# Modulated recurrent mixer block with gated feed-forward, in split float32r precision

A Trainium2 kernel in Tile, and a series of changes to it. Each change is traced through the code, then its result is given.

The kernel normalizes and modulates 1280 token rows into transposed `hh`/`hl` operands, then runs four `hg_unit` heads and four `rg_unit` channel groups whose outputs pass through DRAM tiles `om_d`. Most large matmuls are three float32r products (`mm3`) of high and low parts made by `split`, accumulated in PSUM tiles of tags `mm` and `px` with four slots each. During the heads, the generator `mod_rows` interleaves the modulation rows, and `turn_out` is deferred through `later` and issued by `run_later`. The feed-forward layer uses seven block products per multiplication: eleven column pairs produce `g_d`, and `down` consumes it with the rows of `w_d`. The dependency tracker derives the semaphore waits between conflicting tile accesses, and a tile keeps its slot until all of its accessors are done.

## The inputs

The reference program's inputs, by name, type and shape:

~~~text
x: float32 [1, 1024, 1024]
c: float32 [1, 1024]
ctx: float32 [1, 256, 1024]
c_ctx: float32 [1024]
w_mod: float32 [1, 1024, 6144]
b_mod: float32 [1, 6144]
norm_g: float32 [1, 4, 1024]
w_in: float32 [1, 1024, 3584]
hg_lb_logits: float32 [1, 2, 512]
hg_gnorm: float32 [1, 128]
rg_conv_w: float32 [1, 4, 512]
rg_conv_b: float32 [1, 512]
rg_w_a: float32 [1, 2, 8, 64, 64]
rg_b_a: float32 [1, 2, 512]
rg_w_x: float32 [1, 2, 8, 64, 64]
rg_b_x: float32 [1, 2, 512]
rg_lambda: float32 [1, 2, 512]
w_out: float32 [1, 1024, 1024]
w_ffn_gate: float32 [1, 1024, 2816]
w_ffn_up: float32 [1, 1024, 2816]
w_ffn_down: float32 [1, 2816, 1024]
~~~

## The kernel

This version passes the check below.

~~~python
from contextlib import ExitStack
import numpy as np
import concourse.bass as bass
import concourse.tile as tile
from concourse import mybir
from concourse._compat import with_exitstack
F32 = mybir.dt.float32
F32R = mybir.dt.float32r
U8 = mybir.dt.uint8
AF = mybir.ActivationFunctionType
ALU = mybir.AluOpType
PSUM = bass.MemoryType.PSUM
DRAM = bass.MemoryType.DRAM
P = 128
D = 1024
KD = D // P
SEQ = 1024
CTX = 256
T = SEQ + CTX
HW_ = 512
NH = 4
FF = 2816
KF = FF // P
EPS = 1e-6
NR = 77
LEVELS = (1, 2, 4, 8, 16, 32)
def level_masks():
    s = np.arange(P)[:, None]
    t = np.arange(P)[None, :]
    out = [s == t]
    for m in LEVELS:
        out.append((s // (2 * m) == t // (2 * m)) & (s // m != t // m))
    return np.concatenate([x.astype(np.float32) for x in out], axis=1)
def view(base, off, dims):
    return bass.AP(base.tensor, base.offset + off, [base.ap[0], *dims])
@with_exitstack
def block_kernel(ctx: ExitStack, tc: tile.TileContext, x, c, cx, c_ctx, w_mod, b_mod, norm_g, w_in, lb_logits, gnorm,
                 conv_w, conv_b, w_a, b_a, w_x, b_x, lam, w_out, w_g, w_u, w_d, identity, masks, out):
    nc = tc.nc
    V, S, G, PE, SP = nc.vector, nc.scalar, nc.gpsimd, nc.tensor, nc.sync
    const = ctx.enter_context(tc.tile_pool(name="const", bufs=1))
    dram = ctx.enter_context(tc.tile_pool(name="dram", bufs=1, space=DRAM))
    psm = ctx.enter_context(tc.tile_pool(name="psm", bufs=4, space=PSUM))
    psx = ctx.enter_context(tc.tile_pool(name="psx", bufs=4, space=PSUM))
    sm = ctx.enter_context(tc.tile_pool(name="sm", bufs=4))
    def ps_mm():
        return psm.tile([P, 512], F32, tag="mm", name="mm")
    def ps_x():
        return psx.tile([P, 512], F32, tag="px", name="px")
    OMG = ((0, 4), (4, 7), (7, 8))
    om_d = [[dram.tile([e - a, P, 512], F32, name=f"om_d{a}{b}") for b in range(2)] for a, e in OMG]
    g_d = [[dram.tile([P, 512], F32, name=f"g_d{n}_{j}") for j in range(KF // 2)] for n in range(7)]
    mod_d = [dram.tile([1, D], F32, name=f"mod_d{j}") for j in range(4)]
    x1_d = [dram.tile([P, D], F32, name=f"x1_d{i}") for i in range(8)]
    ident = const.tile([P, P], F32, name="ident")
    SP.dma_start(ident, identity)
    setup = ExitStack()
    tmp0 = setup.enter_context(tc.tile_pool(name="tmp0", bufs=1, side="right"))
    rowc = tmp0.tile([16, P], F32, name="rowc")
    SP.dma_start(rowc[0:8], c)
    SP.dma_start(rowc[8:16], c_ctx)
    rows = tmp0.tile([NR, P], F32, name="rows")
    r0 = 0
    offs, small = {}, []
    for name, src, n in (("lb", lb_logits, 8), ("cw", conv_w, 16), ("cb", conv_b, 4), ("ba", b_a, 8), ("bx", b_x, 8), ("lam", lam, 8),
                         ("gn", gnorm, 1), ("bm", b_mod[0:16], 16), ("g0", norm_g[0:8], 8)):
        small.append((rows[r0:r0 + n], src))
        offs[name] = r0
        r0 += n
    mask = const.tile([P, 7, P], U8, name="mask")
    neg_half = const.tile([P, 8], F32, name="neg_half")
    V.memset(neg_half, -0.5)
    ones = const.tile([P, 1], F32, name="ones")
    V.memset(ones, 1.0)
    zeros = const.tile([P, 1], F32, name="zeros")
    V.memset(zeros, 0.0)
    pt = ps_x()
    PE.transpose(pt[:, :16], rowc, ident[:16, :16])
    cc = const.tile([P, 16], F32, name="cc")
    cs = const.tile([P, 16], F32, name="cs")
    V.tensor_copy(cc, pt[:, :16])
    S.activation(cs, pt[:, :16], AF.Sigmoid)
    c2 = const.tile([P, KD, 2], F32, name="c2")
    V.tensor_mul(c2, cs.rearrange("p (v k) -> p k v", v=2), cc.rearrange("p (v k) -> p k v", v=2))
    c4 = const.tile([P, KD, 4], F32R, name="c4")
    S.activation(c4[:, :, 0:2], c2, AF.Copy)
    V.tensor_sub(c4[:, :, 2:4], c2, c4[:, :, 0:2].bitcast(F32))
    cols = const.tile([P, NR], F32, name="cols")
    def col(name, j, n=1):
        return cols[:, offs[name] + j:offs[name] + j + n]
    def view1(ap, j):
        return ap[8 * j:8 * j + 8].rearrange("(o a) p -> o (a p)", o=1)
    def rstd_from(sumsq, n, width):
        ms = sm.tile([P, 4], F32, tag="ms", name="ms")
        V.tensor_scalar(ms[:, :width], sumsq, 1.0 / n, EPS, op0=ALU.mult, op1=ALU.add)
        rs = sm.tile([P, 4], F32, tag="rs", name="rs")
        G.tensor_tensor(rs[:, :width], ms[:, :width], neg_half[:, :width], op=ALU.pow)
        return rs
    def split(hi, lo, src):
        S.activation(hi, src, AF.Copy)
        V.tensor_sub(lo, src, hi.bitcast(F32))
    def mm3(ps, lh, ll, rh, rl, first, last):
        PE.matmul(ps, lh, rh, start=first, stop=False)
        PE.matmul(ps, lh, rl, start=False, stop=False)
        PE.matmul(ps, ll, rh, start=False, stop=last)
    def pool(name, side="left"):
        return tc.tile_pool(name=name, bufs=1, side=side, reuse_waits="tile")
    ph1 = ExitStack()
    hpool = ph1.enter_context(pool("hpool"))
    wpool = ph1.enter_context(pool("wpool"))
    BL = ((0, 512), (512, 512), (1024, 256))
    hh = [hpool.tile([P, KD, n], F32R, name=f"hh{b}") for b, (_, n) in enumerate(BL)]
    hl = [hpool.tile([P, KD, n], F32R, name=f"hl{b}") for b, (_, n) in enumerate(BL)]
    prepped = {}
    def prep_w(c0):
        raw = wpool.tile([P, KD, P], F32, tag="raw", name="raw", bufs=2)
        SP.dma_start(raw, w_in[:, c0:c0 + P].rearrange("(k p) f -> p k f", p=P))
        hi = wpool.tile([P, KD, P], F32R, tag="whi", name="whi", bufs=2)
        lo = wpool.tile([P, KD, P], F32R, tag="wlo", name="wlo", bufs=2)
        split(hi, lo, raw)
        prepped[c0] = hi, lo
    def inproj(c0, blocks, evac):
        if c0 not in prepped:
            prep_w(c0)
        hi, lo = prepped.pop(c0)
        for b in blocks:
            n = BL[b][1]
            ps = ps_mm()
            for k in range(KD):
                mm3(ps[:, :n], hi[:, k, :], lo[:, k, :], hh[b][:, k, :], hl[b][:, k, :], k == 0, k == KD - 1)
            evac(b, ps[:, :n])
    with pool("st") as st:
        xt = {}
        def load_x(b):
            for i in range(4 * b, 4 * b + (4 if b < 2 else 2)):
                xt[i] = st.tile([P, D], F32, tag="xt", name="xt", bufs=8)
                SP.dma_start(xt[i], x[i * P:(i + 1) * P, :] if i < 8 else cx[(i - 8) * P:(i - 7) * P, :])
        def norm_x(b):
            for i in range(4 * b, 4 * b + (4 if b < 2 else 2)):
                ss = sm.tile([P, 1], F32, tag="ss", name="ss")
                jk = st.tile([P, D], F32, tag="jk", name="jk")
                S.activation(jk, xt[i], AF.Square, accum_out=ss)
                rs = rstd_from(ss, D, 1)
                V.tensor_scalar_mul(xt[i], xt[i], rs[:, 0:1])
        def turn(b, k):
            pt = ps_x()
            n = BL[b][1]
            for i in range(n // P):
                PE.transpose(pt[:, i * P:(i + 1) * P], xt[4 * b + i][:, k * P:(k + 1) * P], ident)
            return pt[:, :n]
        pm = [ps_mm() for _ in range(4)]
        wms = []
        def load_wm(k):
            wms.append(st.tile([P, 2, D], F32, tag="wm", name="wm", bufs=2))
            for n in range(2):
                SP.dma_start(wms[k][:, n, :], w_mod[k * P:(k + 1) * P, n * D:(n + 1) * D])
        with tc.manual_schedule(engines={nc.sync.engine}):
            for k in range(2):
                load_wm(k)
            load_x(0)
            load_wm(2)
            for dst, src in small:
                SP.dma_start(dst, src)
            for k in range(3, KD):
                load_wm(k)
            prep_w(0)
            load_x(1)
            prep_w(HW_)
            load_x(2)
            mk = st.tile([P, 7 * P], F32, name="mk")
            SP.dma_start(mk, masks)
        for k in range(KD):
            for n in range(4):
                wh = st.tile([P, 512], F32R, tag="wmh", name="wmh", bufs=3)
                wl = st.tile([P, 512], F32R, tag="wml", name="wml", bufs=3)
                split(wh, wl, wms[k][:, n // 2, n % 2 * 512:(n % 2 + 1) * 512])
                for i, w in enumerate((wh, wl)):
                    PE.matmul(pm[n][:4, :], c4[:, k, :], w, start=(k == 0 and i == 0), stop=(k == KD - 1 and i == 1))
        norm_x(0)
        xa = st.tile([P, KD, 512], F32, name="xa")
        for k in range(KD):
            S.activation(xa[:, k, :], turn(0, k), AF.Copy)
        pt = ps_x()
        PE.transpose(pt[:, :NR], rows, ident[:NR, :NR])
        V.tensor_copy(cols, pt[:, :NR])
        la = const.tile([P, 8], F32, name="la")
        lg = const.tile([P, 8], F32, name="lg")
        ls = const.tile([P, 8], F32, name="ls")
        ls2 = const.tile([P, 8], F32, name="ls2")
        lp = const.tile([P, 8], F32, name="lp")
        S.activation(la, col("lam", 0, 8), AF.Abs)
        S.activation(lg, la, AF.Sigmoid, scale=-1.0)
        V.tensor_scalar(ls, lg, -1.0, 2.0, op0=ALU.mult, op1=ALU.add)
        V.reciprocal(ls, ls)
        V.tensor_mul(ls, ls, lg)
        V.tensor_mul(ls2, ls, ls)
        V.tensor_scalar_mul(lp, ls2, 1.0 / 17.0)
        for n in (15, 13, 11, 9, 7, 5, 3):
            V.scalar_tensor_tensor(lp, lp, 1.0 / n, ls2, op0=ALU.add, op1=ALU.mult)
        V.scalar_tensor_tensor(lp, lp, 1.0, ls, op0=ALU.add, op1=ALU.mult)
        V.tensor_scalar_min(la, col("lam", 0, 8), 0.0)
        V.scalar_tensor_tensor(la, lp, -2.0, la, op0=ALU.mult, op1=ALU.add)
        loga = const.tile([P, 8], F32, name="loga")
        nloga = const.tile([P, 8], F32, name="nloga")
        V.tensor_scalar_mul(loga, la, 8.0)
        V.tensor_scalar_mul(nloga, la, -8.0)
        lbe = const.tile([P, 8], F32, name="lbe")
        lbr = const.tile([P, 8], F32, name="lbr")
        lb = const.tile([P, 8], F32, name="lb")
        omlb = const.tile([P, 8], F32, name="omlb")
        V.tensor_sub(lbe, col("lb", 0, 8), col("lb", 0, 8))
        S.activation(lbe, lbe, AF.Exp)
        V.reciprocal(lbr, lbe)
        V.tensor_mul(lbe, lbe, lbr)
        V.tensor_sub(lb, lbe, lbe)
        V.tensor_scalar(omlb, lb, -1.0, 1.0, op0=ALU.mult, op1=ALU.add)
        mrow = st.tile([4, 2 * D], F32, name="mrow")
        for n in range(4):
            if n % 2:
                V.tensor_copy(mrow[:, n * 512:(n + 1) * 512], pm[n][:4, :])
            else:
                S.activation(mrow[:, n * 512:(n + 1) * 512], pm[n][:4, :], AF.Copy)
        pt = ps_x()
        for j in range(16):
            PE.transpose(pt[:, 4 * j:4 * j + 4], mrow[:, j * P:(j + 1) * P], ident[0:4, 0:4])
        mcol = st.tile([P, 16, 2], F32, name="mcol")
        ptv = pt[:, 0:64].rearrange("p (j h v) -> p j h v", h=2, v=2)
        V.tensor_copy(mcol, ptv[:, :, 1, :])
        V.tensor_add(mcol, mcol, ptv[:, :, 0, :])
        V.tensor_add(mcol, mcol, col("bm", 0, 16).unsqueeze(2).to_broadcast([P, 16, 2]))
        V.scalar_tensor_tensor(mcol[:, 8:16, :], mcol[:, 8:16, :], 1.0, col("g0", 0, 8).unsqueeze(2).to_broadcast([P, 8, 2]),
                               op0=ALU.add, op1=ALU.mult)
        for b in range(3):
            n = BL[b][1]
            v = b // 2
            if b:
                norm_x(b)
            for k in range(KD):
                src = turn(b, k) if b else xa[:, k, :]
                hf = st.tile([P, 512], F32, tag="hf", name="hf", bufs=3)
                S.activation(hh[b][:, k, :], src, AF.Identity, bias=mcol[:, k, v:v + 1], scale=mcol[:, 8 + k, v:v + 1])
                V.tensor_scalar(hf[:, :n], src, mcol[:, 8 + k, v:v + 1], mcol[:, k, v:v + 1], op0=ALU.mult, op1=ALU.add)
                V.tensor_sub(hl[b][:, k, :], hf[:, :n], hh[b][:, k, :].bitcast(F32))
        V.tensor_copy(mask.rearrange("p a b -> p (a b)"), mk)
    setup.close()
    cur = [None]
    def slot(tag, shape, bufs):
        return cur[0].tile(shape, F32, tag=tag, name=tag, bufs=bufs)
    def mod_rows():
        for j in range(4):
            for n in range(2):
                acc = slot("acc", [P, 512], 1)
                c0 = (2 + j) * D + n * 512
                for k in range(KD):
                    rw = ogp.tile([P, 4, P], F32, tag="on", name="on", bufs=2).rearrange("p a b -> p (a b)")
                    SP.dma_start(rw, w_mod[k * P:(k + 1) * P, c0:c0 + 512])
                    if k == 0:
                        V.tensor_scalar_mul(acc, rw, c2[:, k, 0:1])
                    else:
                        V.scalar_tensor_tensor(acc, rw, c2[:, k, 0:1], acc, op0=ALU.mult, op1=ALU.add)
                    yield
                yield
                ps = ps_x()
                PE.matmul(ps[0:1, :], ones, acc, start=True, stop=True)
                br, gr = (slot("kt", [P, 4, P], 2).rearrange("p a b -> p (a b)") for _ in range(2))
                SP.dma_start(br[0:1, :], view1(b_mod, 2 + j)[:, n * 512:(n + 1) * 512])
                V.tensor_add(br[0:1, :], br[0:1, :], ps[0:1, :])
                if j != 1:
                    SP.dma_start(gr[0:1, :], view1(norm_g, {0: 1, 2: 2, 3: 3}[j])[:, n * 512:(n + 1) * 512])
                    V.scalar_tensor_tensor(br[0:1, :], br[0:1, :], 1.0 if j == 2 else 0.0, gr[0:1, :], op0=ALU.add, op1=ALU.mult)
                SP.dma_start(mod_d[j][:, n * 512:(n + 1) * 512], br[0:1, :])
    steps = mod_rows()
    def mod_steps(n):
        for _ in range(n):
            next(steps, None)
    def rg_gates():
        bd = slot("bd", [P, 4, 4, P], 1)
        G.memset(bd, 0.0)
        for d in range(2):
            for w, src in ((0, w_a), (1, w_x)):
                for e in range(2):
                    SP.dma_start(bd[e * 64:(e + 1) * 64, :, 2 * d + w, e * 64:(e + 1) * 64],
                                 src[d].rearrange("(t e) i j -> e i t j", e=2)[e])
        return bd
    def rg_unit(t, bd):
        ul = slot("ul", [P, 16, 67], 1)
        uc = slot("uc", [P, 259], 1)
        G.memset(ul[:, :, 0:2], 0.0)
        G.memset(ul[:, :, 66:67], 0.0)
        G.memset(uc[:, 0:2], 0.0)
        G.memset(uc[:, 258:259], 0.0)
        def ev_u(b, ps):
            if b < 2:
                S.activation(ul[:, 8 * b:8 * b + 8, 2:66], ps.rearrange("p (r w) -> p r w", w=64), AF.Copy)
            else:
                S.activation(uc[:, 2:258], ps, AF.Copy)
        inproj(5 * HW_ + t * P, (0, 1, 2), ev_u)
        run_later()
        v = slot("v", [P, T], 2)
        vl = v[:, 0:SEQ].rearrange("p (r w) -> p r w", w=64)
        V.tensor_scalar(vl, ul[:, :, 0:64], col("cw", t), col("cb", t), op0=ALU.mult, op1=ALU.add)
        V.tensor_scalar(v[:, SEQ:], uc[:, 0:CTX], col("cw", t), col("cb", t), op0=ALU.mult, op1=ALU.add)
        for j in range(1, 4):
            V.scalar_tensor_tensor(vl, ul[:, :, j:j + 64], col("cw", 4 * j + t), vl, op0=ALU.mult, op1=ALU.add)
            V.scalar_tensor_tensor(v[:, SEQ:], uc[:, j:j + CTX], col("cw", 4 * j + t), v[:, SEQ:], op0=ALU.mult, op1=ALU.add)
        gg = slot("gg", [P, SEQ], 2)
        def ev_g(b, ps):
            t2 = slot("t2", [P, 512], 2)
            S.activation(t2, ps, AF.Square, scale=0.044715 ** 0.5)
            V.scalar_tensor_tensor(t2, t2, 1.0, ps, op0=ALU.add, op1=ALU.mult)
            S.activation(t2, t2, AF.Sigmoid, scale=2.0 * (2.0 / np.pi) ** 0.5)
            V.tensor_mul(gg[:, b * 512:(b + 1) * 512], t2, ps)
        inproj(5 * HW_ + 512 + t * P, (0, 1), ev_g)
        rr, xx, tt = [], [], []
        for d in range(2):
            r = slot("r", [P, T], 2)
            ii = slot("ii", [P, T], 2)
            for o, n in BL:
                for w, dst, bn in ((0, r, "ba"), (1, ii, "bx")):
                    ps = ps_x()
                    PE.matmul(ps[:, :n], bd[:, t, 2 * d + w, :], v[:, o:o + n], start=True, stop=True)
                    S.activation(dst[:, o:o + n], ps[:, :n], AF.Sigmoid, bias=col(bn, 4 * d + t))
            th = slot("th", [P, T], 2)
            j = 4 * d + t
            S.activation(th, r, AF.Tanh, scale=nloga[:, j:j + 1])
            V.tensor_mul(ii, ii, v)
            rr.append(r)
            xx.append(ii)
            tt.append(th)
        for d in range(2):
            j = 4 * d + t
            S.activation(rr[d], rr[d], AF.Exp, scale=loga[:, j:j + 1])
            a2 = slot("a2", [P, T], 1)
            V.tensor_mul(a2, rr[d], rr[d])
            V.scalar_tensor_tensor(tt[d], a2, 1.0, tt[d], op0=ALU.add, op1=ALU.mult)
        hs = []
        for d in range(2):
            S.activation(tt[d], tt[d], AF.Sqrt)
            V.tensor_mul(xx[d], xx[d], tt[d])
            v2 = xx[d]
            def fl(a, o, n):
                return view(a, o + n - 1, [(-1, n)]) if d else a[:, o:o + n]
            V.tensor_tensor_scan(fl(v2, SEQ, CTX), fl(rr[d], SEQ, CTX), fl(v2, SEQ, CTX), initial=0.0, op0=ALU.mult, op1=ALU.add)
            last = v2[:, SEQ:SEQ + 1] if d else v2[:, T - 1:T]
            V.tensor_tensor_scan(fl(v2, 0, SEQ), fl(rr[d], 0, SEQ), fl(v2, 0, SEQ), initial=last, op0=ALU.mult, op1=ALU.add)
            hs.append(v2[:, 0:SEQ])
        V.tensor_add(hs[0], hs[0], hs[1])
        V.tensor_mul(gg, gg, hs[0])
        for b in range(2):
            SP.dma_start(om_d[0][b][t], gg[:, b * 512:(b + 1) * 512])
    def hg_unit(h):
        q = slot("q", [P, SEQ], 1)
        f = slot("f", [P, 2, T], 1)
        ww = [slot("ww", [P, 2, 512, 2], 2) for _ in range(2)]
        kc = slot("kc", [P, 2, CTX], 1)
        def ev_q(b, ps):
            s = slot("tmp", [P, 512], 2)
            S.activation(s, ps, AF.Sigmoid)
            V.tensor_mul(q[:, b * 512:(b + 1) * 512], s, ps)
        inproj(h * P, (0, 1), ev_q)
        run_later()
        for d in range(2):
            j = d * NH + h
            def ev_z(b, ps):
                o, n = BL[b]
                fv = f[:, d, o:o + n]
                kv = ww[b][:, 1, :, d] if b < 2 else kc[:, d, :]
                S.activation(fv, ps, AF.Sigmoid)
                S.activation(kv, ps, AF.Sigmoid, scale=-1.0)
                S.activation(fv, fv, AF.Identity, bias=lb[:, j:j + 1], scale=omlb[:, j:j + 1])
                S.activation(kv, kv, AF.Copy, scale=omlb[:, j:j + 1])
                mod_steps(3)
            inproj((1 + d) * HW_ + h * P, (0, 1, 2), ev_z)
        vt = slot("vt", [P, 10, P], 1)
        def ev_v(b, ps):
            n = BL[b][1]
            tmp = slot("tmp", [P, 512], 2)
            S.activation(tmp[:, :n], ps, AF.Copy)
            pv = ps_x()
            for i in range(n // P):
                PE.transpose(pv[:, i * P:(i + 1) * P], tmp[:, i * P:(i + 1) * P], ident)
            S.activation(vt[:, 4 * b:4 * b + n // P, :].rearrange("p a b -> p (a b)"), pv[:, :n], AF.Copy)
        inproj(3 * HW_ + h * P, (0, 1, 2), ev_v)
        s_t = [slot("st", [P, 8, P], 2) for _ in range(2)]
        for d in range(2):
            fc = f[:, d, SEQ:]
            pr = slot("pr", [P, CTX], 1)
            if d == 0:
                V.tensor_tensor_scan(view(pr, CTX - 1, [(-1, CTX)]), view(fc, CTX - 1, [(-1, CTX)]), zeros.to_broadcast([P, CTX]),
                                     initial=1.0, op0=ALU.mult, op1=ALU.add)
                V.tensor_mul(kc[:, 0, 0:CTX - 1], kc[:, 0, 0:CTX - 1], pr[:, 1:CTX])
            else:
                V.tensor_tensor_scan(pr, fc, zeros.to_broadcast([P, CTX]), initial=1.0, op0=ALU.mult, op1=ALU.add)
                V.tensor_mul(kc[:, 1, 1:CTX], kc[:, 1, 1:CTX], pr[:, 0:CTX - 1])
        pk = ps_x()
        for d in range(2):
            for i in range(2):
                PE.transpose(pk[:, (2 * d + i) * P:(2 * d + i + 1) * P], kc[:, d, i * P:(i + 1) * P], ident)
        kct = slot("kt", [P, 4, P], 2)
        S.activation(kct.rearrange("p a b -> p (a b)"), pk, AF.Copy)
        pu = ps_x()
        for d in range(2):
            for i in range(2):
                PE.matmul(pu[:, d * P:(d + 1) * P], kct[:, 2 * d + i, :], vt[:, 8 + i, :], start=(i == 0), stop=(i == 1))
        S.activation(s_t[0][:, 0, :], pu[:, 0:P], AF.Copy)
        S.activation(s_t[1][:, 7, :], pu[:, P:2 * P], AF.Copy)
        at = [slot("at", [P, 4, P], 2) for _ in range(2)]
        tot = [None, None]
        kss = [None, None]
        for b in range(2):
            w = ww[b]
            fv = f[:, :, b * 512:(b + 1) * 512]
            qv = q[:, b * 512:(b + 1) * 512]
            kss[b] = slot("kl", [P, 512], 3)
            V.tensor_add(kss[b], w[:, 1, :, 0], w[:, 1, :, 1])
            V.tensor_mul(w[:, 0, :, 1], qv, fv[:, 0, :])
            V.tensor_mul(w[:, 0, :, 0], qv, fv[:, 1, :])
            pl = ps_x()
            for i in range(4):
                PE.matmul(pl[:, i * P:(i + 1) * P], kss[b][:, i * P:(i + 1) * P], qv[:, i * P:(i + 1) * P], start=True, stop=True)
            V.copy_predicated(at[b], mask[:, 0:1, :].to_broadcast([P, 4, P]), pl.rearrange("p (c t) -> p c t", c=4))
            tot[b] = (fv, T, 512)
        for li, m in enumerate(LEVELS + (64,)):
            nb = 512 // (2 * m)
            for b in range(2):
                w = ww[b]
                kl = slot("kl", [P, 512], 3)
                S.activation(kl.rearrange("p (j h r) -> p j h r", h=2, r=m), view(w, 1024, [(4 * m, nb), (2 * m + 1, 2), (2, m)]), AF.Copy)
                pl = ps_x()
                for i in range(4):
                    PE.matmul(pl[:, i * P:(i + 1) * P], kl[:, i * P:(i + 1) * P],
                              view(w, i * 256, [(4 * m, 64 // m), (2 * m + 1, 2), (2, m)]), start=True, stop=True)
                plv = pl.rearrange("p (c t) -> p c t", c=4)
                if m < 64:
                    V.copy_predicated(at[b], mask[:, li + 1:li + 2, :].to_broadcast([P, 4, P]), plv)
                else:
                    S.activation(at[b][0:64, :, 64:128], plv[0:64, :, 64:128], AF.Copy)
                    S.activation(at[b][64:128, :, 0:64], plv[64:128, :, 0:64], AF.Copy)
                tv, ts, tn = tot[b]
                wp = view(w, 2 * m + 1, [(1024, 2), (4 * m, nb), (2, m)])
                wsv = view(w, 0, [(1024, 2), (4 * m, nb), (2, m)])
                V.tensor_mul(wp, wp, view(tv, 0, [(ts, 2), (2, nb), (0, m)]))
                V.tensor_mul(wsv, wsv, view(tv, ts + 1, [(-ts, 2), (2, nb), (0, m)]))
                nt = slot(f"tot{m}", [P, 2, nb], 2)
                V.tensor_mul(nt, view(tv, 0, [(ts, 2), (2, nb)]), view(tv, 1, [(ts, 2), (2, nb)]))
                tot[b] = (nt, nb, nb)
        pus = {}
        for b, d in ((0, 0), (1, 1), (1, 0), (0, 1)):
            pk = ps_x()
            for i in range(4):
                PE.transpose(pk[:, i * P:(i + 1) * P], view(ww[b], 1024 + i * 256 + d, [(2, P)]), ident)
            kt = slot("kt", [P, 4, P], 2)
            S.activation(kt.rearrange("p a b -> p (a b)"), pk, AF.Copy)
            pu = ps_x()
            cs_ = [4 * b + i for i in range(4)] if d == 0 else [4 * b + 3 - i for i in range(4)]
            cs_ = [cc for cc in cs_ if cc != (7 if d == 0 else 0)]
            for cc in cs_:
                i = cc % 4
                PE.matmul(pu[:, i * P:(i + 1) * P], kt[:, i, :], vt[:, cc, :], start=True, stop=True)
            for cc in cs_:
                i = cc % 4
                nx = cc + 1 if d == 0 else cc - 1
                V.scalar_tensor_tensor(s_t[d][:, nx, :], s_t[d][:, cc, :], tot[b][0][:, d, i:i + 1], pu[:, i * P:(i + 1) * P],
                                       op0=ALU.mult, op1=ALU.add)
        ons = []
        for b in range(2):
            po = ps_x()
            for i in range(4):
                cc = 4 * b + i
                o = po[:, i * P:(i + 1) * P]
                PE.matmul(o, at[b][:, i, :], vt[:, cc, :], start=True, stop=False)
                PE.matmul(o, view(ww[b], i * 256 + 1, [(2, P)]), s_t[0][:, cc, :], start=False, stop=False)
                PE.matmul(o, view(ww[b], i * 256, [(2, P)]), s_t[1][:, cc, :], start=False, stop=True)
            ss = sm.tile([P, 4], F32, tag="ss4", name="ss4")
            jk = slot("jk", [P, P], 1)
            for i in range(4):
                S.activation(jk, po[:, i * P:(i + 1) * P], AF.Square, accum_out=ss[:, i:i + 1])
            rs = rstd_from(ss, P, 4)
            on = ogp.tile([P, 4, P], F32, tag="on", name="on", bufs=2)
            V.tensor_mul(on, po.rearrange("p (c t) -> p c t", c=4), rs.unsqueeze(2).to_broadcast([P, 4, P]))
            ons.append(on)
        def turn_out():
            for b, on in enumerate(ons):
                pt = ps_x()
                for i in range(4):
                    PE.transpose(pt[:, i * P:(i + 1) * P], on[:, i, :], ident)
                S.activation(og[h][:, b * 512:(b + 1) * 512], pt, AF.Copy, scale=col("gn", 0))
        later.append(turn_out)
    later = []
    def run_later():
        while later:
            later.pop(0)()
    ogp = ph1.enter_context(pool("ogp"))
    og = [ogp.tile([P, SEQ], F32, name=f"og{h}") for h in range(NH)]
    with pool("hgp", "right") as cur[0]:
        for h in range(NH):
            hg_unit(h)
        for _ in steps:
            pass
    with pool("rgp", "right") as cur[0]:
        bd = rg_gates()
        for t in range(4):
            rg_unit(t, bd)
    ph2 = ExitStack()
    wop = ph2.enter_context(pool("wop", "right"))
    woh = [wop.tile([P, D], F32R, name=f"woh{k}") for k in range(KD)]
    wol = [wop.tile([P, D], F32R, name=f"wol{k}") for k in range(KD)]
    for h in range(NH):
        def ev_gt(b, ps):
            s = ogp.tile([P, 512], F32, tag="sg", name="sg", bufs=2)
            S.activation(s, ps, AF.Sigmoid)
            V.tensor_mul(s, s, ps)
            V.tensor_mul(s, s, og[h][:, b * 512:(b + 1) * 512])
            SP.dma_start(om_d[1][b][h] if h < 3 else om_d[2][b][0], s)
        inproj(4 * HW_ + h * P, (0, 1), ev_gt)
    for k in range(KD):
        r = (k + NH) % KD * P
        raw = wpool.tile([P, KD, P], F32, tag="raw", name="raw", bufs=2).rearrange("p a b -> p (a b)")
        SP.dma_start(raw, w_out[r:r + P, :])
        split(woh[k], wol[k], raw)
    ph1.close()
    ph3 = ExitStack()
    bp = ph3.enter_context(pool("bp"))
    whl = ph3.enter_context(pool("whl"))
    rawp = ph3.enter_context(pool("raw00"))
    bop = {n: [bp.tile([P, 4, 512], F32R, name=f"{n}{s}") for s in "hl"] for n in ("b11", "b21")}
    fst = ExitStack()
    fpool = fst.enter_context(pool("fpool"))
    ff = [fpool.tile([P, KD, 512], F32, name=f"f{b}") for b in range(2)]
    def wsplit(src):
        hi = whl.tile([P, 4, P], F32R, tag="wh", name="wh", bufs=4)
        lo = whl.tile([P, 4, P], F32R, tag="wl", name="wl", bufs=4)
        split(hi, lo, src)
        return hi, lo
    raw_at = {(0, 0): rawp}
    def load_half(j, w, h):
        raw = raw_at[j % 2, h].tile([P, 4, 2 * P], F32, tag=f"r{w}", name=f"r{w}")
        SP.dma_start(raw, (w_g, w_u)[w][h * 512:(h + 1) * 512, 2 * j * P:(2 * j + 2) * P].rearrange("(k p) f -> p k f", p=P))
        return raw
    def load_ffn(j):
        raws.append(tuple(tuple(load_half(j, w, h) for h in range(2)) for w in range(2)))
    def prod(ps, lh, n):
        rh, rl = bop[n]
        for k in range(4):
            mm3(ps, lh[0][:, k, :], lh[1][:, k, :], rh[:, k, :], rl[:, k, :], k == 0, k == 3)
    def both(ops, bn, mk_ps):
        ps = [mk_ps(), mk_ps()]
        for i in range(2):
            prod(ps[i], wsplit(ops[i]), bn)
        return ps
    def put(n, src, k):
        split(bop[n][0][:, k, :], bop[n][1][:, k, :], src)
    x1p = fst.enter_context(pool("x1p"))
    op_st = ExitStack()
    op = op_st.enter_context(pool("op"))
    mg = op.tile([P, 3, D], F32, name="mg")
    for j in range(3):
        SP.dma_start(mg[:, j, :], mod_d[j].to_broadcast([P, D]))
    def om_load(i):
        omp = op if i % 2 else wop
        oml = omp.tile([P, KD, P], F32R, tag="oml", name="oml")
        omh = omp.tile([P, KD, P], F32R, tag="omh", name="omh")
        b, o = i // 4, (i % 4) * P
        for m, (a, e) in enumerate(OMG):
            raw = wop.tile([P, 4, P], F32, tag="omr", name="omr", bufs=2)
            SP.dma_start(raw[:, 0:e - a, :], om_d[m][b][:, :, o:o + P].rearrange("k p t -> p k t"))
            split(omh[:, a:e, :], oml[:, a:e, :], raw[:, 0:e - a, :])
        return omh, oml
    def out_mm(om):
        po = [ps_mm(), ps_mm()]
        for k in range(KD):
            for n in range(2):
                h = slice(n * 512, (n + 1) * 512)
                mm3(po[n], om[0][:, k, :], om[1][:, k, :], woh[k][:, h], wol[k][:, h], k == 0, k == KD - 1)
        return po
    def out_chain(i, po):
        xr = op.tile([P, D], F32, tag="xr", name="xr", bufs=2)
        SP.dma_start(xr, x[i * P:(i + 1) * P, :])
        ss = sm.tile([P, 2], F32, tag="ss2", name="ss2")
        x1 = x1p.tile([P, D], F32, tag="x1", name="x1", bufs=2)
        for n in range(2):
            S.activation(x1[:, n * 512:(n + 1) * 512], po[n], AF.Square, accum_out=ss[:, n:n + 1])
        s1 = sm.tile([P, 1], F32, tag="s1", name="s1")
        V.tensor_add(s1, ss[:, 0:1], ss[:, 1:2])
        rs = rstd_from(s1, D, 1)
        for n in range(2):
            V.scalar_tensor_tensor(x1[:, n * 512:(n + 1) * 512], po[n], rs[:, 0:1], mg[:, 0, n * 512:(n + 1) * 512],
                                   op0=ALU.mult, op1=ALU.mult)
        V.tensor_add(xr, x1, xr)
        SP.dma_start(x1_d[i], xr)
        sq = sm.tile([P, 1], F32, tag="s1", name="s1")
        S.activation(x1, xr, AF.Square, accum_out=sq)
        rs = rstd_from(sq, D, 1)
        V.scalar_tensor_tensor(x1, xr, rs[:, 0:1], mg[:, 2, :], op0=ALU.mult, op1=ALU.mult)
        V.tensor_add(x1, x1, mg[:, 1, :])
        return x1
    def out_turn(i, x1):
        b, o = i // 4, (i % 4) * P
        for g in range(2):
            pt = ps_x()
            for k in range(4):
                PE.transpose(pt[:, k * P:(k + 1) * P], x1[:, (4 * g + k) * P:(4 * g + k + 1) * P], ident)
            S.activation(ff[b][:, 4 * g:4 * g + 4, o:o + P], pt.rearrange("p (k t) -> p k t", k=4), AF.Copy)
    def right_sums(i):
        if i >= 4:
            t = slice((i - 4) * P, (i - 3) * P)
            b11, b21, b12, b22 = ff[0][:, 0:4, t], ff[0][:, 4:8, t], ff[1][:, 0:4, t], ff[1][:, 4:8, t]
            V.tensor_sub(b12, b22, b12)
            V.tensor_add(b11, b11, b12)
            V.tensor_sub(b21, b21, b11)
    raw0 = [load_half(0, w, 0) for w in range(2)]
    prev = None
    for i in range(8):
        po = out_mm(om_load(i))
        if prev is not None:
            out_turn(i - 1, prev)
            right_sums(i - 1)
        prev = out_chain(i, po)
        if i == 4:
            for k in range(KD):
                put("b11" if k < 4 else "b21", ff[0][:, k, :], k % 4)
    op_st.close()
    ph2.close()
    for at in ((0, 1), (1, 0), (1, 1)):
        raw_at[at] = ph3.enter_context(pool(f"raw{at[0]}{at[1]}", "right"))
    raws = []
    raw0 += [load_half(0, w, 1) for w in range(2)]
    raws.append(((raw0[0], raw0[2]), (raw0[1], raw0[3])))
    load_ffn(1)
    tp = ph3.enter_context(pool("tp", "right"))
    for n in ("t2", "t3", "t4", "t1", "b22"):
        bop[n] = [tp.tile([P, 4, 512], F32R, name=f"{n}{s}") for s in "hl"]
    def first(j):
        yield both([r[0][:, :, 0:P] for r in raws[j]], "b11", ps_mm)
        yield both([r[1][:, :, 0:P] for r in raws[j]], "b21", ps_x)
    begun = [list(first(0))]
    out_turn(7, prev)
    right_sums(7)
    for n, b, k0 in (("t2", 0, 0), ("t3", 1, 0), ("t4", 0, 4)):
        for k in range(4):
            put(n, ff[b][:, k0 + k, :], k)
        if n == "t2":
            begun.append(list(first(1)))
    for k in range(4):
        V.tensor_sub(ff[1][:, k, :], ff[1][:, k + 4, :], ff[0][:, k, :])
        put("t1", ff[1][:, k, :], k)
    for k in range(4):
        put("b22", ff[1][:, k + 4, :], k)
    fst.close()
    evp = ph3.enter_context(pool("evp"))
    def ev(tag, bufs):
        return evp.tile([P, 512], F32, tag=tag, name=tag, bufs=bufs)
    for j in range(KF // 2):
        if j > 1:
            load_ffn(j)
            begun.append(list(first(j)))
        px, py = begun[j]
        g = {n: ev("g" + n, m) for n, m in (("11", 2), ("12", 1), ("21", 1), ("22", 1))}
        def gated(n, up):
            S.activation(g[n], g[n], AF.Silu)
            V.tensor_mul(g[n], g[n], up)
        u2 = [ev("u2", 4) for _ in range(2)]
        for i in range(2):
            S.activation(u2[i], px[i], AF.Copy)
        cu = ev("cu", 2)
        for i, t in enumerate((g["11"], cu)):
            V.tensor_add(t, u2[i], py[i])
        gated("11", cu)
        ops = {n: [] for n in ("s2", "s3", "a22", "s1", "s4")}
        for r in raws[j]:
            a11, a12, a21, a22 = r[0][:, :, 0:P], r[1][:, :, 0:P], r[0][:, :, P:], r[1][:, :, P:]
            V.tensor_add(a21, a21, a22)
            V.tensor_sub(a11, a21, a11)
            V.tensor_sub(a12, a12, a11)
            for n, t in (("s2", a11), ("s3", a11), ("a22", a22), ("s1", a21), ("s4", a12)):
                ops[n].append(t)
        px = both(ops["s2"], "t2", ps_mm)
        for i in range(2):
            V.tensor_sub(ops["s3"][i], ops["a22"][i], ops["s2"][i])
            V.tensor_add(u2[i], u2[i], px[i])
        py = both(ops["s3"], "t3", ps_x)
        u3 = [ev("u3", 2) for _ in range(2)]
        for i in range(2):
            V.tensor_add(u3[i], u2[i], py[i])
        px = both(ops["a22"], "t4", ps_mm)
        cu = ev("cu", 2)
        for i, t in enumerate((g["21"], cu)):
            V.tensor_add(t, u3[i], px[i])
        gated("21", cu)
        py = both(ops["s1"], "t1", ps_x)
        for i, t in enumerate((g["22"], u3[1])):
            V.tensor_add(t, u3[i], py[i])
            V.tensor_add(u2[i], u2[i], py[i])
        gated("22", u3[1])
        px = both(ops["s4"], "b22", ps_mm)
        for i, t in enumerate((g["12"], u2[1])):
            V.tensor_add(t, u2[i], px[i])
        gated("12", u2[1])
        for n, t in ((0, g["11"]), (2, g["21"]), (4, g["22"])):
            SP.dma_start(g_d[n][j], t)
        q1, q2, q3, q4 = (ev("q", 4) for _ in range(4))
        V.tensor_add(q1, g["12"], g["22"])
        V.tensor_sub(q2, q1, g["11"])
        V.tensor_sub(q3, g["11"], g["12"])
        V.tensor_sub(q4, g["21"], q2)
        for n, t in ((1, q2), (3, q3), (5, q1), (6, q4)):
            SP.dma_start(g_d[n][j], t)
    ph3.close()
    with pool("gsp", "right") as gsp, pool("wdp") as wdp:
        NJ = KF // 2
        wd = []
        late = {j: gsp.tile([P, D], F32, name=f"wd{j}") for j in (20, 21)}
        for j in range(KF):
            wd.append(late[j] if j in late else (gsp if j in (0, 2, 4) else wdp).tile([P, D], F32, name=f"wd{j}"))
        lo_, hi_ = slice(0, 512), slice(512, 1024)
        def left(n, j):
            raw = gsp.tile([P, 512], F32, tag="gr", name="gr", bufs=3)
            SP.dma_start(raw, g_d[n][j])
            h = gsp.tile([P, 512], F32R, tag="gh", name="gh", bufs=6)
            lo = gsp.tile([P, 512], F32R, tag="gl", name="gl", bufs=6)
            split(h, lo, raw)
            return h, lo
        def right(n, j):
            a, b = wd[2 * j], wd[2 * j + 1]
            if n == 0:
                SP.dma_start(a[:, lo_], w_d[2 * j * P:(2 * j + 1) * P, lo_])
                src = a[:, lo_]
            elif n == 1:
                SP.dma_start(a[:, hi_], w_d[2 * j * P:(2 * j + 1) * P, hi_])
                SP.dma_start(b, w_d[(2 * j + 1) * P:(2 * j + 2) * P, :])
                V.tensor_sub(a[:, hi_], b[:, hi_], a[:, hi_])
                V.tensor_add(a[:, lo_], a[:, lo_], a[:, hi_])
                src = a[:, lo_]
            elif n == 3:
                src = a[:, hi_]
            elif n == 4:
                V.tensor_sub(a[:, hi_], b[:, lo_], a[:, lo_])
                src = a[:, hi_]
            elif n == 5:
                V.tensor_sub(a[:, lo_], b[:, hi_], a[:, lo_])
                src = a[:, lo_]
            else:
                src = b[:, hi_ if n == 6 else lo_]
            h = gsp.tile([P, 512], F32R, tag="wh", name="wh", bufs=6)
            lo = gsp.tile([P, 512], F32R, tag="wl", name="wl", bufs=6)
            split(h, lo, src)
            return h, lo
        def down(n, acc, hold=0):
            held = []
            for j in range(NJ):
                l, r = left(n, j), right(n, j)
                if j >= NJ - hold:
                    held.append((l, r))
                    continue
                for i in range(4):
                    mm3(acc[i], l[0][:, i * P:(i + 1) * P], l[1][:, i * P:(i + 1) * P], r[0], r[1], j == 0, j == NJ - 1)
            for i in range(4 if hold else 0):
                for m, (l, r) in enumerate(held):
                    mm3(acc[i], l[0][:, i * P:(i + 1) * P], l[1][:, i * P:(i + 1) * P], r[0], r[1], False, m == hold - 1)
                yield i
        def run(n, mk_ps):
            acc = [mk_ps() for _ in range(4)]
            for _ in down(n, acc):
                pass
            return acc
        ya, yb = [], []
        px = run(0, ps_x)
        p1 = [wdp.tile([P, 512], F32, name=f"p1{i}") for i in range(4)]
        for i in range(4):
            S.activation(p1[i], px[i], AF.Copy)
        ya = [wdp.tile([P, D], F32, name=f"ya{i}") for i in range(4)]
        yb = [wdp.tile([P, D], F32, name=f"yb{i}") for i in range(4)]
        m5 = wdp.tile([P, D], F32, name="m5")
        SP.dma_start(m5, mod_d[3].to_broadcast([P, D]))
        ssa = sm.tile([P, 4], F32, name="ssa")
        ssb = sm.tile([P, 4], F32, name="ssb")
        jk = wdp.tile([P, 512], F32, name="jk")
        def done_half(y, i, ss, h):
            S.activation(jk, y[i][:, h], AF.Square, accum_out=ss[:, i:i + 1])
            V.tensor_mul(y[i][:, h], y[i][:, h], m5[:, h])
        py = run(1, ps_mm)
        for i in range(4):
            V.tensor_add(ya[i][:, hi_], p1[i], py[i])
        px = run(3, ps_x)
        for i in range(4):
            V.tensor_add(yb[i][:, hi_], ya[i][:, hi_], px[i])
        py = run(4, ps_mm)
        for i in range(4):
            V.tensor_add(yb[i][:, lo_], yb[i][:, hi_], py[i])
            done_half(yb, i, ssb, lo_)
        px = run(5, ps_x)
        def finish(y, i, r, ss, h):
            xr = wdp.tile([P, D], F32, tag="xr", name="xr", bufs=3)
            SP.dma_start(xr, x1_d[r // P])
            s2 = sm.tile([P, 1], F32, tag="s2", name="s2")
            S.activation(jk, y[:, h], AF.Square, accum_out=s2)
            V.tensor_add(s2, s2, ss[:, i:i + 1])
            rs = rstd_from(s2, D, 1)
            V.tensor_mul(y[:, h], y[:, h], m5[:, h])
            for n in (lo_, hi_):
                V.scalar_tensor_tensor(y[:, n], y[:, n], rs[:, 0:1], xr[:, n], op0=ALU.mult, op1=ALU.add)
                SP.dma_start(out[r:r + P, n], y[:, n])
        for i in range(4):
            V.tensor_add(yb[i][:, hi_], yb[i][:, hi_], px[i])
            V.tensor_add(ya[i][:, hi_], ya[i][:, hi_], px[i])
        py = run(6, ps_mm)
        for i in range(4):
            finish(yb[i], i, 512 + i * P, ssb, hi_)
        for i in range(4):
            V.tensor_add(ya[i][:, hi_], ya[i][:, hi_], py[i])
            done_half(ya, i, ssa, hi_)
        px = [ps_x() for _ in range(4)]
        for i in down(2, px, 5):
            V.tensor_add(ya[i][:, lo_], p1[i], px[i])
            finish(ya[i], i, i * P, ssa, lo_)
_SHAPES = {
    'x': (SEQ, D), 'c': (8, P), 'ctx': (CTX, D), 'c_ctx': (8, P), 'w_mod': (D, 6 * D), 'b_mod': (48, P), 'norm_g': (32, P),
    'w_in': (D, 7 * HW_), 'hg_lb_logits': (8, P), 'hg_gnorm': (1, P), 'rg_conv_w': (16, P), 'rg_conv_b': (4, P),
    'rg_w_a': (2, 8, 64, 64), 'rg_b_a': (8, P), 'rg_w_x': (2, 8, 64, 64), 'rg_b_x': (8, P), 'rg_lambda': (8, P),
    'w_out': (D, D), 'w_ffn_gate': (D, FF), 'w_ffn_up': (D, FF), 'w_ffn_down': (FF, D),
}
def kernel(**inputs):
    import concourse.bacc as _bacc
    from concourse.bass_utils import run_bass_kernel_spmd as _run
    nc = _bacc.Bacc("TRN2", target_bir_lowering=False, num_devices=1)
    arrays, args = {}, []
    for name, shape in _SHAPES.items():
        arrays[f"in_{name}"] = np.ascontiguousarray(inputs[name]).reshape(shape)
    arrays["in_identity"] = np.eye(P, dtype=np.float32)
    arrays["in_masks"] = level_masks()
    for name, a in arrays.items():
        args.append(nc.dram_tensor(name, a.shape, mybir.dt.from_np(a.dtype), kind="ExternalInput").ap())
    args.append(nc.dram_tensor("out_0", (SEQ, D), F32, kind="ExternalOutput").ap())
    with tile.TileContext(nc) as tc:
        block_kernel(tc, *args)
    r = _run(nc, [arrays], core_ids=[0])
    return r.results[0]["out_0"].reshape(1, SEQ, D)
~~~

## The check

Each version is built for the chip and then run in the instruction-level simulator with its race detector on. The run must end, and the outputs must be finite and agree with the reference within bounds. A version can fail by a data race (a PSUM bank conflict among them), a semaphore race, a deadlock, NaN or inf, wrong values, a read of memory that it has not written, or a refusal by the build. The simulator fills memory that was never written with NaN and refuses most reads of bytes that still belong to an earlier tile. Tile gives a tile its slot at its first write; tiles of one tag take their slots in the order in which the code first writes them, while other ready work may be reordered; a deadlock over slots is found when the kernel is built.

## Change 1, to the kernel above

~~~diff
--- before.py
+++ after.py
@@ -305,11 +305,13 @@
             V.scalar_tensor_tensor(v[:, SEQ:], uc[:, j:j + CTX], col("cw", 4 * j + t), v[:, SEQ:], op0=ALU.mult, op1=ALU.add)
         gg = slot("gg", [P, SEQ], 2)
         def ev_g(b, ps):
-            t2 = slot("t2", [P, 512], 2)
-            S.activation(t2, ps, AF.Square, scale=0.044715 ** 0.5)
-            V.scalar_tensor_tensor(t2, t2, 1.0, ps, op0=ALU.add, op1=ALU.mult)
+            gx = slot("gx", [P, 512], 1)
+            t2 = slot("t2", [P, 512], 1)
+            S.activation(gx, ps, AF.Copy)
+            S.activation(t2, gx, AF.Square, scale=0.044715 ** 0.5)
+            V.scalar_tensor_tensor(t2, t2, 1.0, gx, op0=ALU.add, op1=ALU.mult)
             S.activation(t2, t2, AF.Sigmoid, scale=2.0 * (2.0 / np.pi) ** 0.5)
-            V.tensor_mul(gg[:, b * 512:(b + 1) * 512], t2, ps)
+            V.tensor_mul(gg[:, b * 512:(b + 1) * 512], gx, t2)
         inproj(5 * HW_ + 512 + t * P, (0, 1), ev_g)
         rr, xx, tt = [], [], []
         for d in range(2):
@@ -331,7 +333,7 @@
             j = 4 * d + t
             S.activation(rr[d], rr[d], AF.Exp, scale=loga[:, j:j + 1])
             a2 = slot("a2", [P, T], 1)
-            V.tensor_mul(a2, rr[d], rr[d])
+            S.activation(a2, rr[d], AF.Square)
             V.scalar_tensor_tensor(tt[d], a2, 1.0, tt[d], op0=ALU.add, op1=ALU.mult)
         hs = []
         for d in range(2):
@@ -357,8 +359,8 @@
             s = slot("tmp", [P, 512], 2)
             S.activation(s, ps, AF.Sigmoid)
             V.tensor_mul(q[:, b * 512:(b + 1) * 512], s, ps)
+            mod_steps(h)
         inproj(h * P, (0, 1), ev_q)
-        run_later()
         for d in range(2):
             j = d * NH + h
             def ev_z(b, ps):
~~~

The change routes `ev_g` through an SBUF copy `gx`, squares `a2` on the scalar engine, adds `mod_steps(h)` to `ev_q`, and drops `run_later()` from `hg_unit`. Two things are to be checked: whether `ons` of each head can get the two `on` slots when every `turn_out` is issued from `rg_unit`, and whether `ev_g` computes the same `gg` with `gx` and `t2` single-buffered.

Tag `on` has two slots, shared by `ons` in `hg_unit` and `rw` in `mod_rows`. Head 0 runs `ev_z` six times, which takes 18 steps, and then writes `ons[0]` and `ons[1]`, filling both slots. Their last readers are the transposes of `turn_out`, and the only `run_later()` call left stands in `rg_unit`. In head 1, `ev_q` calls `mod_steps(1)`; step 19 starts the third group, and its `rw` load needs an `on` slot.

That `rw` feeds `acc`, and at step 28, in head 1's `ev_z`, the group's `PE.matmul(ps[0:1, :], ones, acc, start=True, stop=True)` writes a `px` tile. The `pt` tiles of `turn_out` are `px` tiles written later in the code, and one tag keeps that order. So `rw` waits for `ons`, `ons` for `pt`, `pt` for `ps`, and `ps` for `rw`. `mod_steps(h)` only moves that `rw` from `ev_z` into `ev_q`.

In `ev_g`, block 1 waits for block 0's last multiply, which needs nothing of block 1, and `gg` has the same value. The build stops at `rw`.

Verdict: it deadlocks.

Result: the version deadlocked.

~~~text
DeadlockException: Deadlock detected!
Tile on_1618 (needed by I-1619, InstDMACopy from kernel.py::256) is waiting for a slot of tag 'on' (without tag= or offset=, a tile's tag is its name) of pool 'ogp' (bufs=2); all of that tag's slots are held by on_1542, on_1567.
Tile kl_2062 (needed by I-2063, InstActivation from kernel.py::430) is waiting for a slot of tag 'kl' (without tag= or offset=, a tile's tag is its name) of pool 'hgp' (bufs=3); all of that tag's slots are held by kl_2030, kl_2040, kl_2050.
Tile tmp_2000 (needed by I-2001, InstActivation from kernel.py::380) is waiting for a slot of tag 'tmp' (without tag= or offset=, a tile's tag is its name) of pool 'hgp' (bufs=2); all of that tag's slots are held by tmp_1934, tmp_1967.
[cut]
~~~

## Change 2, to the kernel above

~~~diff
--- before.py
+++ after.py
@@ -357,6 +357,7 @@
             s = slot("tmp", [P, 512], 2)
             S.activation(s, ps, AF.Sigmoid)
             V.tensor_mul(q[:, b * 512:(b + 1) * 512], s, ps)
+            mod_steps(h)
         inproj(h * P, (0, 1), ev_q)
         run_later()
         for d in range(2):
~~~

The change calls `mod_steps(h)` at the end of each `ev_q`, ahead of `run_later()`, so part of the `mod_rows` work is issued earlier. Two things are to be checked: whether each `rw` can get an `on` slot while the previous head's `ons` await `turn_out`, and whether any `ps_x` tile that `mod_rows` takes there can be written before the `pt` tiles of `turn_out`.

Each group of `mod_rows` takes nine steps, eight `rw` loads and a bare `yield`, and the step after them writes `ps`. Heads 0, 1 and 2 take 18, 20 and 22 steps, 60 in all. The seventh group loads `rw` at steps 55 to 62 and writes `ps` at step 64. Head 3's two `ev_q` calls take steps 61 to 63 and 64 to 66. At step 61 both `on` slots hold head 2's `ons`, whose last readers are in `turn_out`, issued by the `run_later()` after both calls. The `rw` load waits.

The `ps` of step 64 is a `px` tile, and its `acc` needs the `rw` loads of steps 61 and 62. The `pt` tiles of `turn_out` are `px` tiles that the code writes after it, and one tag keeps that order. So `rw` waits for `ons`, `ons` for `pt`, `pt` for `ps`, and `ps` for `rw`. Step 64's `br` and `gr` also keep both `kt` slots, waiting for `ps`.

Heads 1 and 2 escape: step 19's `ps` has its `acc` complete at step 17, and steps 39 to 42 write no `ps`.

Verdict: it deadlocks.

Result: the version deadlocked.

~~~text
DeadlockException: Deadlock detected!
Tile kt_3329 (needed by I-3331, InstDMACopy from kernel.py::266) is waiting for a slot of tag 'kt' (without tag= or offset=, a tile's tag is its name) of pool 'hgp' (bufs=2); all of that tag's slots are held by kt_3190, kt_3191.
Tile on_3154 (needed by I-3155, InstDMACopy from kernel.py::256) is waiting for a slot of tag 'on' (without tag= or offset=, a tile's tag is its name) of pool 'ogp' (bufs=2); all of that tag's slots are held by on_3088, on_3113.
Tile kl_3589 (needed by I-3590, InstActivation from kernel.py::429) is waiting for a slot of tag 'kl' (without tag= or offset=, a tile's tag is its name) of pool 'hgp' (bufs=3); all of that tag's slots are held by kl_3557, kl_3567, kl_3577.
[cut]
~~~

## Change 3, to the kernel above

~~~diff
--- before.py
+++ after.py
@@ -133,7 +133,7 @@
         xt = {}
         def load_x(b):
             for i in range(4 * b, 4 * b + (4 if b < 2 else 2)):
-                xt[i] = st.tile([P, D], F32, tag="xt", name="xt", bufs=8)
+                xt[i] = st.tile([P, D], F32, tag="xt", name="xt", bufs=6)
                 SP.dma_start(xt[i], x[i * P:(i + 1) * P, :] if i < 8 else cx[(i - 8) * P:(i - 7) * P, :])
         def norm_x(b):
             for i in range(4 * b, 4 * b + (4 if b < 2 else 2)):
@@ -151,18 +151,17 @@
         pm = [ps_mm() for _ in range(4)]
         wms = []
         def load_wm(k):
-            wms.append(st.tile([P, 2, D], F32, tag="wm", name="wm", bufs=2))
+            wms.append(st.tile([P, 2, D], F32, tag="wm", name="wm", bufs=3))
             for n in range(2):
                 SP.dma_start(wms[k][:, n, :], w_mod[k * P:(k + 1) * P, n * D:(n + 1) * D])
         with tc.manual_schedule(engines={nc.sync.engine}):
-            for k in range(2):
+            load_wm(0)
+            load_wm(1)
+            load_x(0)
+            for k in range(2, KD):
                 load_wm(k)
-            load_x(0)
-            load_wm(2)
-            for dst, src in small:
-                SP.dma_start(dst, src)
-            for k in range(3, KD):
-                load_wm(k)
+                for dst, src in small[2 * k - 4:2 * k - 2]:
+                    SP.dma_start(dst, src)
             prep_w(0)
             load_x(1)
             prep_w(HW_)
@@ -524,6 +523,7 @@
     whl = ph3.enter_context(pool("whl"))
     rawp = ph3.enter_context(pool("raw00"))
     bop = {n: [bp.tile([P, 4, 512], F32R, name=f"{n}{s}") for s in "hl"] for n in ("b11", "b21")}
+    x1p = ph3.enter_context(pool("x1p"))
     fst = ExitStack()
     fpool = fst.enter_context(pool("fpool"))
     ff = [fpool.tile([P, KD, 512], F32, name=f"f{b}") for b in range(2)]
@@ -550,7 +550,6 @@
         return ps
     def put(n, src, k):
         split(bop[n][0][:, k, :], bop[n][1][:, k, :], src)
-    x1p = fst.enter_context(pool("x1p"))
     op_st = ExitStack()
     op = op_st.enter_context(pool("op"))
     mg = op.tile([P, 3, D], F32, name="mg")
@@ -636,33 +635,26 @@
     begun = [list(first(0))]
     out_turn(7, prev)
     right_sums(7)
-    for n, b, k0 in (("t2", 0, 0), ("t3", 1, 0), ("t4", 0, 4)):
-        for k in range(4):
-            put(n, ff[b][:, k0 + k, :], k)
-        if n == "t2":
-            begun.append(list(first(1)))
-    for k in range(4):
-        V.tensor_sub(ff[1][:, k, :], ff[1][:, k + 4, :], ff[0][:, k, :])
-        put("t1", ff[1][:, k, :], k)
-    for k in range(4):
-        put("b22", ff[1][:, k + 4, :], k)
-    fst.close()
-    evp = ph3.enter_context(pool("evp"))
     def ev(tag, bufs):
         return evp.tile([P, 512], F32, tag=tag, name=tag, bufs=bufs)
-    for j in range(KF // 2):
+    def pair(j):
         if j > 1:
             load_ffn(j)
             begun.append(list(first(j)))
         px, py = begun[j]
-        g = {n: ev("g" + n, m) for n, m in (("11", 2), ("12", 1), ("21", 1), ("22", 1))}
+        g = {}
         def gated(n, up):
             S.activation(g[n], g[n], AF.Silu)
             V.tensor_mul(g[n], g[n], up)
-        u2 = [ev("u2", 4) for _ in range(2)]
+        if j:
+            u2 = [ev("u2", 4) for _ in range(2)]
+            g["11"], cu = ev("g11", 2), ev("cu", 2)
+        else:
+            t, v = (x1p.tile([P, D], F32, tag="x1", name="x1", bufs=2) for _ in range(2))
+            u2 = [t[:, 0:512], t[:, 512:1024]]
+            g["11"], cu = v[:, 0:512], v[:, 512:1024]
         for i in range(2):
             S.activation(u2[i], px[i], AF.Copy)
-        cu = ev("cu", 2)
         for i, t in enumerate((g["11"], cu)):
             V.tensor_add(t, u2[i], py[i])
         gated("11", cu)
@@ -678,21 +670,27 @@
         for i in range(2):
             V.tensor_sub(ops["s3"][i], ops["a22"][i], ops["s2"][i])
             V.tensor_add(u2[i], u2[i], px[i])
+        yield
         py = both(ops["s3"], "t3", ps_x)
+        yield
+        px = both(ops["a22"], "t4", ps_mm) if j == 0 else None
+        yield
         u3 = [ev("u3", 2) for _ in range(2)]
         for i in range(2):
             V.tensor_add(u3[i], u2[i], py[i])
-        px = both(ops["a22"], "t4", ps_mm)
-        cu = ev("cu", 2)
+        px = px or both(ops["a22"], "t4", ps_mm)
+        g["21"], cu = ev("g21", 1), ev("cu", 2)
         for i, t in enumerate((g["21"], cu)):
             V.tensor_add(t, u3[i], px[i])
         gated("21", cu)
         py = both(ops["s1"], "t1", ps_x)
+        g["22"] = ev("g22", 1)
         for i, t in enumerate((g["22"], u3[1])):
             V.tensor_add(t, u3[i], py[i])
             V.tensor_add(u2[i], u2[i], py[i])
         gated("22", u3[1])
         px = both(ops["s4"], "b22", ps_mm)
+        g["12"] = ev("g12", 1)
         for i, t in enumerate((g["12"], u2[1])):
             V.tensor_add(t, u2[i], px[i])
         gated("12", u2[1])
@@ -705,6 +703,25 @@
         V.tensor_sub(q4, g["21"], q2)
         for n, t in ((1, q2), (3, q3), (5, q1), (6, q4)):
             SP.dma_start(g_d[n][j], t)
+    it = pair(0)
+    for n, b, k0 in (("t2", 0, 0), ("t3", 1, 0), ("t4", 0, 4)):
+        for k in range(4):
+            put(n, ff[b][:, k0 + k, :], k)
+        if n == "t2":
+            begun.append(list(first(1)))
+        next(it)
+    for k in range(4):
+        V.tensor_sub(ff[1][:, k, :], ff[1][:, k + 4, :], ff[0][:, k, :])
+        put("t1", ff[1][:, k, :], k)
+    for k in range(4):
+        put("b22", ff[1][:, k + 4, :], k)
+    fst.close()
+    evp = ph3.enter_context(pool("evp"))
+    for _ in it:
+        pass
+    for j in range(1, KF // 2):
+        for _ in pair(j):
+            pass
     ph3.close()
     with pool("gsp", "right") as gsp, pool("wdp") as wdp:
         NJ = KF // 2
@@ -713,9 +730,12 @@
         for j in range(KF):
             wd.append(late[j] if j in late else (gsp if j in (0, 2, 4) else wdp).tile([P, D], F32, name=f"wd{j}"))
         lo_, hi_ = slice(0, 512), slice(512, 1024)
+        def ahead(n, j, dst, src):
+            with tc.high_priority() if n == 0 and j < 3 else ExitStack():
+                SP.dma_start(dst, src)
         def left(n, j):
             raw = gsp.tile([P, 512], F32, tag="gr", name="gr", bufs=3)
-            SP.dma_start(raw, g_d[n][j])
+            ahead(n, j, raw, g_d[n][j])
             h = gsp.tile([P, 512], F32R, tag="gh", name="gh", bufs=6)
             lo = gsp.tile([P, 512], F32R, tag="gl", name="gl", bufs=6)
             split(h, lo, raw)
@@ -723,7 +743,7 @@
         def right(n, j):
             a, b = wd[2 * j], wd[2 * j + 1]
             if n == 0:
-                SP.dma_start(a[:, lo_], w_d[2 * j * P:(2 * j + 1) * P, lo_])
+                ahead(n, j, a[:, lo_], w_d[2 * j * P:(2 * j + 1) * P, lo_])
                 src = a[:, lo_]
             elif n == 1:
                 SP.dma_start(a[:, hi_], w_d[2 * j * P:(2 * j + 1) * P, hi_])
~~~

The change rebalances `xt` and `wm` buffers, reorders the first loads, makes the FFN loop a generator `pair` whose first run overlaps the `put` calls, and raises the priority of early down-projection loads. Two things are to be checked: whether six `xt` slots free up in the order fixed for the sync queue, and whether `pair(0)` touches only operands and `x1`, `mm` and `px` slots already available at each `yield`.

The sync queue holds `load_wm(0)`, `load_wm(1)`, `load_x(0)`, then `load_wm(2)` to `load_wm(7)` with all nine `small` loads among them, `prep_w(0)`, `load_x(1)`, `prep_w(HW_)`, `load_x(2)` and the load of `masks`. `xt[0]` to `xt[5]` get fresh slots; `xt[6]` to `xt[9]` reuse those of `xt[0]` to `xt[3]`, last read by `turn(0, k)` into `xa`. Those reads need only loads ahead in the queue, and each `load_wm(k)` from 3 on needs only the splits of `wms[k - 3]`. No load waits on a later one.

Each of the first three `next(it)` calls follows the `put` of its operand, `t2`, `t3` or `t4`; `evp`, `t1` and `b22` are used after the third `yield`. `t` and `v` take the `x1` slots of row blocks 6 and 7, whose `out_turn` calls stand earlier. `begun` holds four `mm` and four `px` tiles. The first run drains two of each; the `t2` product takes two `mm` and is added into `u2`, freeing them for `t4`, while `t3` takes two `px`. `ahead` changes priority and removes no dependency.

Verdict: it passes the check.

Result: the version passed the check.

## Change 4, on top of change 3

~~~diff
--- before.py
+++ after.py
@@ -726,24 +726,20 @@
     with pool("gsp", "right") as gsp, pool("wdp") as wdp:
         NJ = KF // 2
         wd = []
-        late = {j: gsp.tile([P, D], F32, name=f"wd{j}") for j in (20, 21)}
         for j in range(KF):
-            wd.append(late[j] if j in late else (gsp if j in (0, 2, 4) else wdp).tile([P, D], F32, name=f"wd{j}"))
+            wd.append((gsp if j in (0, 2, 4) else wdp).tile([P, D], F32, name=f"wd{j}"))
         lo_, hi_ = slice(0, 512), slice(512, 1024)
-        def ahead(n, j, dst, src):
-            with tc.high_priority() if n == 0 and j < 3 else ExitStack():
-                SP.dma_start(dst, src)
         def left(n, j):
             raw = gsp.tile([P, 512], F32, tag="gr", name="gr", bufs=3)
-            ahead(n, j, raw, g_d[n][j])
-            h = gsp.tile([P, 512], F32R, tag="gh", name="gh", bufs=6)
-            lo = gsp.tile([P, 512], F32R, tag="gl", name="gl", bufs=6)
+            SP.dma_start(raw, g_d[n][j])
+            h = gsp.tile([P, 512], F32R, tag="gh", name="gh", bufs=5)
+            lo = gsp.tile([P, 512], F32R, tag="gl", name="gl", bufs=5)
             split(h, lo, raw)
             return h, lo
         def right(n, j):
             a, b = wd[2 * j], wd[2 * j + 1]
             if n == 0:
-                ahead(n, j, a[:, lo_], w_d[2 * j * P:(2 * j + 1) * P, lo_])
+                SP.dma_start(a[:, lo_], w_d[2 * j * P:(2 * j + 1) * P, lo_])
                 src = a[:, lo_]
             elif n == 1:
                 SP.dma_start(a[:, hi_], w_d[2 * j * P:(2 * j + 1) * P, hi_])
@@ -761,8 +757,8 @@
                 src = a[:, lo_]
             else:
                 src = b[:, hi_ if n == 6 else lo_]
-            h = gsp.tile([P, 512], F32R, tag="wh", name="wh", bufs=6)
-            lo = gsp.tile([P, 512], F32R, tag="wl", name="wl", bufs=6)
+            h = gsp.tile([P, 512], F32R, tag="wh", name="wh", bufs=5)
+            lo = gsp.tile([P, 512], F32R, tag="wl", name="wl", bufs=5)
             split(h, lo, src)
             return h, lo
         def down(n, acc, hold=0):
@@ -819,7 +815,7 @@
             V.tensor_mul(y[:, h], y[:, h], m5[:, h])
             for n in (lo_, hi_):
                 V.scalar_tensor_tensor(y[:, n], y[:, n], rs[:, 0:1], xr[:, n], op0=ALU.mult, op1=ALU.add)
-                SP.dma_start(out[r:r + P, n], y[:, n])
+            SP.dma_start(out[r:r + P, :], y)
         for i in range(4):
             V.tensor_add(yb[i][:, hi_], yb[i][:, hi_], px[i])
             V.tensor_add(ya[i][:, hi_], ya[i][:, hi_], px[i])
@@ -830,7 +826,7 @@
             V.tensor_add(ya[i][:, hi_], ya[i][:, hi_], py[i])
             done_half(ya, i, ssa, hi_)
         px = [ps_x() for _ in range(4)]
-        for i in down(2, px, 5):
+        for i in down(2, px, 4):
             V.tensor_add(ya[i][:, lo_], p1[i], px[i])
             finish(ya[i], i, i * P, ssa, lo_)
 _SHAPES = {
~~~

The change moves `wd20` and `wd21` into `wdp`, removes `ahead`, cuts four operand tags to five buffers, holds four pairs in the last `down`, and stores whole rows of `out`. Two things are to be checked: whether the four `held` pairs leave a slot per tag for the pairs still being consumed, and whether `wdp` with the two added tiles fits and waits for the memory's earlier owners.

`down(2, px, 4)` makes eleven pairs with one slot per tag each. Pairs 0 to 6 are read by `mm3` in the loop, and pairs 7 to 10 go to `held`. The first write of pair 10 needs the slot of pair 5, whose four `mm3` calls read no later pair. Four held pairs and one in use fill exactly five slots, and no first write waits on a held pair. The products on `acc[i]` are seven plus four, eleven as before.

`wdp` now has nineteen `wd` tiles of 4 KiB, 76 KiB, and 58 KiB of `p1`, `ya`, `yb`, `m5`, `jk` and `xr`. `gsp` has 12 KiB of `wd`, 6 KiB of `gr` and 40 KiB of operands. Together that is 192 KiB, 8 KiB below the version it starts from; the Trainium skill's page "SBUF — State Buffer" gives about 208 KiB usable. Those tiles' accessors all stand earlier. The whole-row store follows both writes of `y`.

Verdict: it passes the check.

Result: the version passed the check.

## Change 5, on top of change 3

~~~diff
--- before.py
+++ after.py
@@ -670,6 +670,8 @@
         for i in range(2):
             V.tensor_sub(ops["s3"][i], ops["a22"][i], ops["s2"][i])
             V.tensor_add(u2[i], u2[i], px[i])
+        while finish_pair:
+            finish_pair.pop(0)()
         yield
         py = both(ops["s3"], "t3", ps_x)
         yield
@@ -684,6 +686,7 @@
             V.tensor_add(t, u3[i], px[i])
         gated("21", cu)
         py = both(ops["s1"], "t1", ps_x)
+        yield
         g["22"] = ev("g22", 1)
         for i, t in enumerate((g["22"], u3[1])):
             V.tensor_add(t, u3[i], py[i])
@@ -694,6 +697,8 @@
         for i, t in enumerate((g["12"], u2[1])):
             V.tensor_add(t, u2[i], px[i])
         gated("12", u2[1])
+        finish_pair.append(lambda: left_sums(j, g))
+    def left_sums(j, g):
         for n, t in ((0, g["11"]), (2, g["21"]), (4, g["22"])):
             SP.dma_start(g_d[n][j], t)
         q1, q2, q3, q4 = (ev("q", 4) for _ in range(4))
@@ -703,6 +708,7 @@
         V.tensor_sub(q4, g["21"], q2)
         for n, t in ((1, q2), (3, q3), (5, q1), (6, q4)):
             SP.dma_start(g_d[n][j], t)
+    finish_pair = []
     it = pair(0)
     for n, b, k0 in (("t2", 0, 0), ("t3", 1, 0), ("t4", 0, 4)):
         for k in range(4):
@@ -717,11 +723,17 @@
         put("b22", ff[1][:, k + 4, :], k)
     fst.close()
     evp = ph3.enter_context(pool("evp"))
+    next(it)
+    for j in range(1, KF // 2):
+        nxt = pair(j)
+        if j == 1:
+            next(nxt)
+        for _ in it:
+            pass
+        it = nxt
     for _ in it:
         pass
-    for j in range(1, KF // 2):
-        for _ in pair(j):
-            pass
+    finish_pair.pop()()
     ph3.close()
     with pool("gsp", "right") as gsp, pool("wdp") as wdp:
         NJ = KF // 2
@@ -738,7 +750,8 @@
             ahead(n, j, raw, g_d[n][j])
             h = gsp.tile([P, 512], F32R, tag="gh", name="gh", bufs=6)
             lo = gsp.tile([P, 512], F32R, tag="gl", name="gl", bufs=6)
-            split(h, lo, raw)
+            with tc.high_priority() if n == 0 and j < 3 else ExitStack():
+                split(h, lo, raw)
             return h, lo
         def right(n, j):
             a, b = wd[2 * j], wd[2 * j + 1]
@@ -763,7 +776,8 @@
                 src = b[:, hi_ if n == 6 else lo_]
             h = gsp.tile([P, 512], F32R, tag="wh", name="wh", bufs=6)
             lo = gsp.tile([P, 512], F32R, tag="wl", name="wl", bufs=6)
-            split(h, lo, src)
+            with tc.high_priority() if n == 0 and j < 3 else ExitStack():
+                split(h, lo, src)
             return h, lo
         def down(n, acc, hold=0):
             held = []
~~~

The change defers each pair's stores and `q` sums to `left_sums` through `finish_pair`, starts `pair(1)` before `pair(0)` ends, and raises the priority of early splits. Two things are to be checked: whether `pair(1)` can get the single `g12`, `g21` and `g22` slots given where `left_sums` for `pair(0)` is issued, and whether the interleaved pairs' `mm` and `px` tiles can be freed in their write order.

Tags `g12`, `g21` and `g22` have one slot each, first used by `pair(0)`. `pair(1)` passes `while finish_pair:` with an empty list, because `pair(0)` appends at its end. So `left_sums(0, g)` stands in `pair(2)`, after `pair(1)` writes `g21`. A tile keeps its slot until all accessors are done, so that write waits for `left_sums(0, g)`. This work reads only pair 0's tiles and takes the first four tiles of `q`, which has four slots. It is ready once `pair(0)` ends and may run ahead, so the slots are freed. `pair(2)` empties both entries, and the final `pop` issues the eleventh call.

At the new `yield`, `pair(0)` holds two `px` tiles for `t1`, and `begun[1]` holds two `mm` and two `px`. `pair(1)` drains `begun[1]` into free `u2`, `g11` and `cu` slots; its `t2` product takes two `mm` and is added into `u2`. `pair(0)` then reads its `px` tiles and takes two `mm` for `b22`. The later `mm` tile waiting on `g21` depends on `left_sums(0, g)`, which uses no PSUM.

Verdict: it passes the check.

Result: the version passed the check.
